# A change to a kernel

A Trainium2 kernel in raw Bass. Each change is traced through the code before it is run; then its result is given, and at the end why.

## The inputs

From the reference program:

~~~python
D_MODEL = 1024
BATCH = 1
SEQ = 256
DEPTH = 2
N_EVEN = (DEPTH + 1) // 2
N_ODD = DEPTH // 2
A_QK_DIM = 64
A_V_DIM = 2 * A_QK_DIM
A_WIDTH = D_MODEL // 2
A_HEADS = A_WIDTH // A_V_DIM
ROPE_DIM = A_QK_DIM // 4
ROPE_THETA = 500000.0
Q_BLOCK = 128
B_WIDTH = D_MODEL // 2
B_HEADS = 8
B_HEAD_DIM = B_WIDTH // B_HEADS
CONV_WIDTH = 4
LRU_C = 8.0
IN_WIDTH = 3 * A_WIDTH + 2 * B_WIDTH
POOL_WINDOWS = (2, 4, 8, 16)
POOL_GROUPS = len(POOL_WINDOWS)
POOL_GROUP_DIM = D_MODEL // POOL_GROUPS
FFN_DIM = 2816
N_EXPERTS = 8
TOP_K = 2
EXPERT_DIM = 3584
NORM_EPS = 1e-6
SUBLN_EPS = 1e-5
DEPTH_2 = 1
GRID_W = 64
CTX_LEN = 256
CHUNK = 64
F_TINY = 1e-30
DN_HEADS = 4
DN_DK = 128
DN_DV = 128
DN_QK = DN_HEADS * DN_DK
DN_V = DN_HEADS * DN_DV
CONV_K = 3
HG_HEADS = 4
HG_DK = 128
HG_DV = 128
HG_K = HG_HEADS * HG_DK
HG_V = HG_HEADS * HG_DV
N_GROUPS = 4
EXPERTS_PER_GROUP = 8
N_EXPERTS_2 = N_GROUPS * EXPERTS_PER_GROUP
TOP_K_IN_GROUP = 2
D_EXPERT = D_MODEL // 2
MOE_BLOCK = 128
def setup_inputs(seed=0):
    out = dict(first_inputs(seed))
    for name, value in second_inputs(seed + 1).items():
        if name != "x":
            out[name + "_2"] = value
    return out
def setup_inputs(seed=0):
    import zlib
    import numpy as np
    out = dict(_drawn_inputs(seed))
    spreads = {}
    factors = {'rg_ba': 8.0,
     'rg_bx': 8.0,
     'ctx_2': 4.888,
     'c_ctx_2': 8.0,
     'b_ada_2': 3.017,
     'g_mix_2': 8.0,
     'g_ffn_2': 5.401,
     'g_final_2': 7.408,
     'dn_norm_g_2': 8.0,
     'hg_norm_g_2': 8.0,
     'b_router_grp_2': 8.0,
     'b_router_exp_2': 35.772}
    for name, (base, spread) in spreads.items():
        noise = np.random.default_rng([zlib.crc32(name.encode()), seed]).standard_normal(out[name].shape)
        drawn = base * np.exp(spread * noise) if base else spread * noise
        out[name] = jnp.asarray(drawn.astype(out[name].dtype))
    for name, factor in factors.items():
        out[name] = (out[name] * factor).astype(out[name].dtype)
    return out
~~~

## The kernel

This version passes the check below. Parts that the changes do not touch are left out, as marked.

~~~python
import math
from contextlib import ExitStack
import numpy as np
import concourse.bass as bass
from concourse import mybir
F32 = mybir.dt.float32
ALU = mybir.AluOpType
ACT = mybir.ActivationFunctionType
AX = mybir.AxisListType
P = 128
D = 1024
KC = D // P
S = 256
NT = S // P
# ... lines 15 to 18 left out
E1, F1 = 8, 3584
E2, F2 = 32, 512
UW = 512
C1, C2 = 96, 64
NSLOT = 6
SLOT = 4096
# ... lines 25 to 27 left out
C_ID, C_ONE, C_LE, C_GE, C_IOTA = 0, 128, 256, 384, 512
# ... lines 29 to 37 left out
    at, out = 0, {}
# ... lines 39 to 100 left out
        for half in (0, 8):
# ... lines 102 to 105 left out
    s_, t_ = np.arange(S)[:, None], np.arange(S)[None, :]
# ... lines 107 to 110 left out
def build(nc, ins, out):
    ctx = ExitStack()
    with ctx:
        sems, count = {}, {}
        def sem(name):
            if name not in sems:
                sems[name] = ctx.enter_context(nc.semaphore(name))
            return sems[name]
# ... lines 119 to 128 left out
        def inc(name):
            if name not in shared:
                return sem(name)
            k = emitted[name] = emitted.get(name, 0) + 1
            group, value = place[name, k]
            emitted[group] = emitted.get(group, 0) + 1
            assert emitted[group] == value, (name, k)
            return sem(group)
        def at(name, value):
            if name not in shared:
                return sem(name), value
            group, total = place[name, value]
            return sem(group), total
        def sb(name, shape):
            return ctx.enter_context(nc.sbuf_tensor(name, shape, F32))
        ring = sb("ring", [P, NSLOT, SLOT])
        res = sb("res", [P, NT, D])
# ... lines 146 to 155 left out
        ps = ctx.enter_context(nc.psum_tensor("ps", [P, 8, 512], F32))
        def area(off, *dims):
            n = int(np.prod(dims))
            assert off + n <= NAR, (off, dims)
            v = arena[:, off:off + n]
            if len(dims) == 2:
# ... lines 162 to 167 stand in the diff
            n = int(np.prod(dims))
# ... lines 169 to 172 left out
            if len(dims) == 2:
                v = v.rearrange("p (a b) -> p a b", a=dims[0])
# ... lines 175 to 180 stand in the diff
                v = ps[:, b, 0:dims[0] * dims[1]].rearrange("p (a b) -> p a b", a=dims[0])
            return v
        ident = table[:, C_ID:C_ID + P]
        ones = table[:, C_ONE:C_ONE + P]
        tri_le = table[:, C_LE:C_LE + P]
        tri_ge = table[:, C_GE:C_GE + P]
        iota = table[:, C_IOTA:C_IOTA + P]
# ... lines 188 to 196 left out
        def over(ap, n):
            shape = list(ap.shape)
            return ap[..., None].to_broadcast(shape + [n])
# ... lines 200 to 229 left out
        brow = area(4096, D)
# ... lines 231 to 238 stand in the diff
        GcT = area(5632, 2, NT, P)
        ysb = area(6144, D)
# ... lines 241 to 250 left out
        mx1, mx2, dm, e2_, g1_, g2_ = sm(NT), sm(NT), sm(NT), sm(NT), sm(NT), sm(NT)
        i1_ = sm(NT)
        lgt = area(9216, NT, E2)
# ... lines 254 to 256 left out
        seli = area(9536, NT, E2)
        rank = area(9600, NT, E2 + 2)
        comb = area(9700, NT, E2 + 2)
        cmax, rnd, rndt = sm(1), sm(1), sm(1)
        rounds_i = [ctx.enter_context(nc.sbuf_tensor("rounds%d" % i, [P, 1], mybir.dt.int32)) for i in range(2)]
# ... lines 262 to 270 left out
        gsum, gmx, gprob = sm(NT), sm(NT), sm(NT)
# ... lines 272 to 284 left out
        WK = [[area(8192 + 4608 * d + 512 * i, H, P) for i in range(9)] for d in range(2)]
# ... lines 286 to 317 left out
        glrow = area(10240, D)
        wre = area(11264, KC, 36)
# ... lines 320 to 339 stand in the diff
                w = w[0]
# ... lines 341 to 350 left out
        FU = [(u * UW, min(UW, FFN - u * UW)) for u in range(-(-FFN // UW))]
# ... lines 352 to 357 left out
        plan += [("poolw", ins["pool_w"][0].rearrange("g (k p) n -> p (g k) n", p=P), 8, S, ("pool_y", 1))]
# ... lines 359 to 365 stand in the diff
        READ = {"k": ("k_proj", 4), "v": ("v2_proj", 4), "q": ("q_proj", 1), "zd": ("zd_proj", 1), "hq": ("hq_proj", 1),
# ... lines 367 to 369 left out
        plan2 += [("brd", *rows("w_br_dn_2", 0, 4), ("br", 4)), ("brh", *rows("w_br_hg_2", 0, 4), ("br", 8))]
# ... lines 371 to 381 stand in the diff
        def p1_count(s_, d, l):
# ... lines 383 to 393 left out
        def _(sp):
            def load(i, before):
                _, src, k, n, _ = entry(i)
                if before:
                    sp.wait_ge(*at(before[0], before[1]))
                if src is None:
# ... lines 400 to 447 stand in the diff
                            sp.wait_ge(*at("m2_u", need))
                        if part == 2 and need is not None:
                            sp.wait_ge(*at("m2_dn", need))
                        for j in range(2):
# ... lines 452 to 454 left out
                            dst = ring[:, s_, :].rearrange("p (k n) -> p k n", k=KC if part < 2 else 4)
# ... lines 456 to 460 left out
            def overflow_pairs():
                sp.wait_ge(*at("rounds2_ready", 1))
                rounds = sp.value_load(rounds_i[1][0:1, 0:1], min_val=1, max_val=8)
                with sp.If(rounds > 1):
                    sp.wait_ge(*at("m2_dn", PAIRS))
                    with sp.Fori(1, rounds) as r:
                        stream_pairs("x", r * PAIRS, [None] * NSLOT)
                        sp.wait_ge(*at("m2_dn", r * PAIRS + PAIRS))
                        sp.sem_inc(sem("rounds_streamed"), 1)
            before = [None] * NSLOT
            for i in range(len(plan)):
                if i == 1:
                    sp.wait_ge(*at("rows_in", 16 * (len(ROWS_A) + len(ROWS_B))))
                    sp.wait_ge(*at("x_in", 16))
# ... lines 475 to 487 stand in the diff
            stream_pairs("m", 0, before)
            overflow_pairs()
            sp.wait_ge(*at("result", 1))
            sp.dma_start(out[0].rearrange("(t p) d -> p t d", p=P), res[:, :, :]).then_inc(inc("out_stored"), 16)
            sp.wait_ge(*at("out_stored", 16))
        @block.tensor
        def _(pe):
            mm = nc.tensor.matmul
            def take(name):
                i = number[name]
                _, src, k, n, _ = entry(i)
                pe.wait_ge(*at("loaded%d" % (i % NSLOT), 16 * (i // NSLOT + 1)))
                return slot(i, k, n)
            def chain(outp, pairs):
                n = len(pairs)
                for i, (l, r) in enumerate(pairs):
                    last = mm(outp, l, r, start=(i == 0), stop=(i == n - 1))
                return last
# ... lines 506 to 533 left out
            def mlp_up(g, u, j, n, T, hsrc):
                if n >= 4:
                    pe.wait_ge(*at("act_ready", n - 3))
                chain(ps[:, n % 4, 0:T], [(g[:, k, j * P:(j + 1) * P], hsrc[:, k, :]) for k in range(KC)])
# ... lines 538 to 626 stand in the diff
                def gather(g, b):
                    pe.wait_ge(*at("m2_G", R * G_ + g + 1))
                    if not isinstance(g, int):
                        pe.wait_ge(*at("m2_added", (R * G_ + g) * 2 - 1))
                    elif x == "x":
                        pe.wait_ge(*at("m2_added", (R * G_ + g) * 2))
                    for k in range(KC):
                        chain(ps[:, 2 + k // 4, (k % 4) * P:(k % 4 + 1) * P],
                              [(xnA[:, t, k * P:(k + 1) * P], m_G[:, t, :]) for t in range(NT)])
                    for t in range(NT):
                        last = nc.tensor.transpose(ps[:, 7, t * P:(t + 1) * P], m_Gc[:, t, :], ident)
                    last.then_inc(inc("m2_gath"), 1)
                def scatter(k, b):
                    pe.wait_ge(*at("m2_y", R * PAIRS + k + 1))
                    pe.wait_ge(*at("m2_gcT", R * G_ + k + 1))
                    for t in range(NT):
                        for c in range(2):
                            last = mm(ps[:, (6 if t == 0 else 4) + c, :], GcT[:, 1 - b, t, :], ysb[:, c * 512:(c + 1) * 512],
                                      start=True, stop=True)
                        last.then_inc(inc("m2_scat"), 1)
                def pair(p, b):
                    x_ = xgT[:, b, :].rearrange("p (k c) -> p k c", k=KC)
# ... lines 649 to 678 left out
            def routed_pairs():
                pe.wait_ge(*at("sel2_ready", 1))
                E = E2
                mm(ps[:, 7, 0:E], tri_le, seli[:, 0, 0:E], start=True, stop=True)
                chain(ps[:, 7, E:2 * E], [(ones, seli[:, 0, 0:E]), (tri_le, seli[:, 1, 0:E])])
                chain(ps[:, 7, 2 * E:3 * E], [(ones, seli[:, 0, 0:E]), (ones, seli[:, 1, 0:E])]).then_inc(inc("rank2_sum"), 1)
                pe.wait_ge(*at("rounds2_ready", 1))
                pe.sem_inc(sem("m2_y"), 1)
                pairs_round("m", 0)
                rounds = pe.value_load(rounds_i[1][0:1, 0:1], min_val=1, max_val=8)
# ... lines 689 to 708 stand in the diff
            nc.tensor.transpose(ps[:, 7, 128:128 + NB], rowsB[0:NB, :], ident[0:NB, 0:NB]).then_inc(inc("colsT_ready"), 1)
# ... lines 710 to 797 left out
            for n in range(len(chunks) + 1):
# ... lines 799 to 803 left out
                if n >= 1:
                    u, j = chunks[n - 1]
                    d_ = take("fd%d" % u)
# ... lines 807 to 829 left out
            pe.wait_ge(*at("router1_in", 16))
# ... lines 831 to 837 stand in the diff
                chain(ps[:, 4 + m, S:2 * S], [(w[:, k, m * P:(m + 1) * P], hT[:, k, S:2 * S]) for k in range(KC)])
# ... lines 839 to 1101 left out
        def _(ve):
            V = nc.vector
            def done(ins_, name="ve_step"):
                count[name] = count.get(name, 0) + 1
                ins_.then_inc(inc(name), 1)
                ve.wait_ge(*at(name, count[name]))
# ... lines 1108 to 1128 left out
            def top(E, lg_, m, oh):
                done(V.tensor_reduce(m, lg_, AX.X, ALU.max))
                done(V.tensor_tensor(oh, lg_, over(m, E), ALU.is_equal))
# ... lines 1132 to 1147 stand in the diff
                    done(V.tensor_tensor(g1_, g1_, scale, ALU.mult))
                done(V.tensor_tensor(g2_, e2_, g1_, ALU.mult))
                done(V.tensor_tensor(o1, o1, over(g1_, E), ALU.mult))
                done(V.tensor_tensor(o2, o2, over(g2_, E), ALU.mult))
# ... lines 1152 to 1158 stand in the diff
                    done(V.tensor_scalar(rndt, cmax, float(k * C), None, ALU.is_gt))
                    done(V.tensor_tensor(rnd, rnd, rndt, ALU.add))
# ... lines 1161 to 1225 stand in the diff
                def select(g):
# ... lines 1227 to 1235 left out
                def add(k):
                    for t in range(NT):
                        ve.wait_ge(*at("m2_scat", (R * G_ + k) * 2 + t + 1))
                        a_ = facc[:, t, :].rearrange("p (c n) -> p c n", c=2)
                        o = 6 if t == 0 else 4
                        V.tensor_tensor(a_, a_, ps[:, o:o + 2, :], ALU.add).then_inc(inc("m2_added"), 1)
# ... lines 1242 to 1408 left out
            norm(4)
# ... lines 1410 to 1423 stand in the diff
            for t in range(NT):
# ... lines 1425 to 1477 left out
            for s_ in range(4):
# ... lines 1479 to 1510 left out
                for l in range(1, len(LEVELS)):
                    for d in range(2):
                        T, U = WK[d][4], WK[d][5]
# ... lines 1514 to 1653 left out
            for t in range(NT):
# ... lines 1655 to 1661 stand in the diff
                for b in range(2):
# ... lines 1663 to 1676 left out
        def _(ac):
            def act(*a, **k):
                return nc.scalar.activation(*a, **k)
            def done(ins_, name="ac_step"):
                count[name] = count.get(name, 0) + 1
                ins_.then_inc(inc(name), 1)
                ac.wait_ge(*at(name, count[name]))
            def norm(i, src=res, need=None):
# ... lines 1685 to 1688 left out
                done(last, "sumsq")
# ... lines 1690 to 1733 stand in the diff
                    ac.wait_ge(*at("m2_gath", R * G_ + g + 1))
                    act(GcT[:, b, :, :], ps[:, 7, 0:NT * P].rearrange("p (t q) -> p t q", t=NT), ACT.Copy).then_inc(inc("m2_gcT"), 1)
# ... lines 1736 to 1747 left out
            def routed_pairs():
                pairs_round("m", 0)
                rounds = ac.value_load(rounds_i[1][0:1, 0:1], min_val=1, max_val=8)
# ... lines 1751 to 1811 left out
            for n in range(FFN // P):
# ... lines 1813 to 1815 left out
                act(sgb[:, n % 4, :], ps[:, n % 4, 0:256], ACT.Silu).then_inc(inc("sg_ready"), 1)
            norm(2)
            ac.wait_ge(*at("ctx_in", 16))
# ... lines 1819 to 1826 stand in the diff
            done(act(kc, kc, ACT.Silu))
# ... lines 1828 to 1933 left out
            done(act(frow.rearrange("p (a b) -> p a b", a=2), ps[:, 4:6, :], ACT.Copy), "frow_ready")
# ... lines 1935 to 1941 stand in the diff
        def _(po):
            G = nc.gpsimd
            po.dma_start(res[:, :, :], ins["x"][0].rearrange("(t p) d -> p t d", p=P)).then_inc(inc("x_in"), 16)
            po.dma_start(table[:, :], ins["k_table"]).then_inc(inc("table_in"), 16)
            po.dma_start(const1, ins["k_table1"]).then_inc(inc("table1_in"), 16)
# ... lines 1947 to 2022 left out
    arrays, ins = {}, {}
# ... lines 2024 to 2028 left out
        ins[name] = nc.dram_tensor("in_" + name, a.shape, mybir.dt.from_np(a.dtype), kind="ExternalInput").ap()
# ... lines 2030 to 2033 left out
~~~

## The check

Each version is built for the chip and then run in the instruction-level simulator with its race detector on. The run must end, and the outputs must be finite and agree with the reference within bounds. A version can fail by a data race, a semaphore race, a deadlock, NaN or inf, wrong values, a read of memory that it has not written, or a refusal by the build. The simulator fills memory that was never written with NaN and refuses most reads of bytes that still belong to an earlier tile.

## Change 1, to the kernel above

~~~diff
--- before.py
+++ after.py
@@ -162,6 +162,8 @@
                 return v.rearrange("p (a b) -> p a b", a=dims[0])
             if len(dims) == 3:
                 return v.rearrange("p (a b c) -> p a b c", a=dims[0], b=dims[1])
+            if len(dims) == 4:
+                return v.rearrange("p (a b c d) -> p a b c d", a=dims[0], b=dims[1], c=dims[2])
             return v
         taken = [0]
         def sm(*dims):
@@ -175,6 +177,7 @@
             if len(dims) == 3:
                 v = v.rearrange("p (a b c) -> p a b c", a=dims[0], b=dims[1])
             return v
+        flat = ps[:, :, :].rearrange("p b n -> p (b n)")
         def bank(b, *dims):
             v = ps[:, b, :]
             if len(dims) == 2:
@@ -231,8 +234,11 @@
         poolT = area(5120, KC, S)
         rw1 = area(17000, KC, E1)
         xnA = xn
-        m_act = area(12288, 8, P)
-        m_sg = area(2048, 8, P)
+        un_sg = area(2048, 3, P)
+        un_actT = area(12288, 4, 3, 32)
+        un_act = area(12672, 3, P)
+        un_Gc = area(13056, NT, 3, 4, 32)
+        un_GcT = area(13824, 2, NT * 3, P)
         xgT = area(3072, 2, KC * P)
         m_G = area(5120, NT, P)
         m_Gc = area(5376, NT, P)
@@ -320,20 +326,6 @@
         brt = area(11600, 36)
         lg36 = area(11700, NT, 36)
         epsc = sm(1)
-        class Moe:
-            def __init__(self, n, experts, per, U, C, wg, wu, wd, load0):
-                self.n, self.experts, self.per, self.U, self.C, self.load0 = n, experts, per, U, C, load0
-                self.wg, self.wu, self.wd = wg, wu, wd
-                self.E = experts // per
-                self.W = per * C
-                self.chunks = 4 * self.E * U
-            def own(self, c):
-                o = self.C * (c // 4 if self.per > 1 else 0)
-                return slice(o, o + self.C)
-        def moe_sources(moe, e, j):
-            return (moe.wg[e, :, j * UW:(j + 1) * UW].rearrange("(k p) n -> p k n", p=P),
-                    moe.wu[e, :, j * UW:(j + 1) * UW].rearrange("(k p) n -> p k n", p=P),
-                    moe.wd[e, j * UW:(j + 1) * UW, :].rearrange("(k p) n -> p k n", p=P))
         def cols(name, c0, n=512, k=KC):
             w = ins[name]
             if len(w.shape) == 3:
@@ -359,7 +351,8 @@
         while len(plan) % NSLOT:
             plan.append(("pad%d" % len(plan), None, 0, 0, ("down_done", 1)))
         M1 = len(plan)
-        moe1 = Moe(1, E1, 1, F1 // UW, C1, ins["moe_wg"][0], ins["moe_wu"][0], ins["moe_wd"][0], M1)
+        U1 = F1 // UW
+        UNITS = E1 * U1
         number = {e[0]: i for i, e in enumerate(plan)}
         COL = {"k": 512, "v": 1024, "q": 0, "zd": 1536, "hq": 2064, "f0": 2576, "hi": 3600, "f1": 3088, "hz": 4112,
                "gd0": 4624, "gd1": 5136, "gh0": 5648, "gh1": 6160}
@@ -371,11 +364,10 @@
         plan2 += [("wo%d" % i, *cols("w_out_2", 512 * i), ("y2_ready", i + 1)) for i in range(2)]
         while len(plan2) % NSLOT:
             plan2.append(("padb%d" % len(plan2), None, 0, 0, ("y2_ready", 1)))
-        P2 = M1 + 3 * moe1.E * moe1.U
+        P2 = M1 + 3 * UNITS
         M2 = P2 + len(plan2)
         number.update({e[0]: P2 + i for i, e in enumerate(plan2)})
         PAIRS = E2 // 2
-        moe2 = Moe(2, E2, 2, 1, C2, ins["w_exp_gate_2"][0], ins["w_exp_up_2"][0], ins["w_exp_down_2"][0], M2)
         def entry(i):
             return plan[i] if i < M1 else plan2[i - P2]
         TILE = ((2, 3, 0, 1), (3, 2, 1, 0))
@@ -400,48 +392,39 @@
                     sp.sem_inc(sem("loaded%d" % (i % NSLOT)), 16)
                 else:
                     sp.dma_start(slot(i, k, n), src).then_inc(inc("loaded%d" % (i % NSLOT)), 16)
-            def load_unit(moe, x, e, j, par, gu, dn):
-                for t, src in enumerate(moe_sources(moe, e, j)):
-                    need = (gu, gu, dn)[t]
-                    if isinstance(need, tuple):
-                        sp.wait_ge(*at(need[0], need[1]))
-                    elif need is not None:
-                        sp.wait_ge(*at("m%d_%s" % (moe.n, "dn" if t == 2 else "gu"), need))
-                    s_ = 3 * par + t
-                    dst = ring[:, s_, :].rearrange("p (k n) -> p k n", k=KC if t < 2 else 4)
-                    sp.dma_start(dst, src).then_inc(inc("%sloaded%d" % ("" if x == "m" else "x%d_" % moe.n, s_)), 16)
-            def stream(moe, x, R, first):
-                per = 2 * moe.U
-                def unit(p, w):
-                    v = p * per + w
-                    e, j = 2 * p + w // moe.U, w % moe.U
-                    load_unit(moe, x, e, j, w % 2, R + 4 * v - 4, R + 4 * v)
-                for w in range(per):
-                    if w < 2:
-                        for t, src in enumerate(moe_sources(moe, w // moe.U, w % moe.U)):
-                            s_ = 3 * w + t
+            def stream_units(x, R, first):
+                def load(e, w, j, up, down):
+                    for t, (name, k) in enumerate((("moe_wg", KC), ("moe_wu", KC), ("moe_wd", 4))):
+                        s_ = 3 * (w % 2) + t
+                        if up is None:
                             if first[s_]:
                                 sp.wait_ge(*at(first[s_][0], first[s_][1]))
-                            dst = ring[:, s_, :].rearrange("p (k n) -> p k n", k=KC if t < 2 else 4)
-                            sp.dma_start(dst, src).then_inc(inc("%sloaded%d" % ("" if x == "m" else "x%d_" % moe.n, s_)), 16)
-                    else:
-                        unit(0, w)
-                with sp.Fori(1, moe.E // 2) as p:
-                    for w in range(per):
-                        unit(p, w)
-            def overflow(moe):
-                sp.wait_ge(*at("rounds%d_ready" % moe.n, 1))
-                N = moe.chunks
-                rounds = sp.value_load(rounds_i[moe.n - 1][0:1, 0:1], min_val=1, max_val=8)
+                        elif t < 2:
+                            sp.wait_ge(*at("m1_up", up))
+                        else:
+                            sp.wait_ge(*at("m1_dn", down))
+                        src = ins[name][0][e, :, j * UW:(j + 1) * UW] if t < 2 else ins[name][0][e, j * UW:(j + 1) * UW, :]
+                        sp.dma_start(ring[:, s_, :].rearrange("p (k n) -> p k n", k=k), src.rearrange("(k p) n -> p k n", p=P))\
+                            .then_inc(inc("%sloaded%d" % ("" if x == "m" else "x1_", s_)), 16)
+                for w in range(2 * U1):
+                    n = R * UNITS + w - 1
+                    load(w // U1, w, w % U1, n if w >= 2 else None, n)
+                with sp.Fori(1, E1 // 2) as p:
+                    for w in range(2 * U1):
+                        n = R * UNITS + 2 * U1 * p + w - 1
+                        load(2 * p + w // U1, w, w % U1, n, n)
+            def overflow_units():
+                sp.wait_ge(*at("rounds1_ready", 1))
+                rounds = sp.value_load(rounds_i[0][0:1, 0:1], min_val=1, max_val=8)
                 with sp.If(rounds > 1):
-                    sp.wait_ge(*at("m%d_dn" % moe.n, N + 4))
+                    sp.wait_ge(*at("m1_dn", UNITS))
                     with sp.Fori(1, rounds) as r:
-                        stream(moe, "x", r * N, [None] * NSLOT)
-                        sp.wait_ge(*at("m%d_dn" % moe.n, r * N + N + 4))
+                        stream_units("x", r, [None] * NSLOT)
+                        sp.wait_ge(*at("m1_dn", r * UNITS + UNITS))
                         sp.sem_inc(sem("rounds_streamed"), 1)
             def stream_pairs(x, R, first):
                 def load_pair(p, need):
-                    for part, w in enumerate((moe2.wg, moe2.wu, moe2.wd)):
+                    for part, w in enumerate([ins[n][0] for n in ("w_exp_gate_2", "w_exp_up_2", "w_exp_down_2")]):
                         if part == 0 and need is not None:
                             sp.wait_ge(*at("m2_g", need))
                         if part == 1 and need is not None:
@@ -475,13 +458,9 @@
                     sp.wait_ge(*at("table_in", 16))
                 load(i, before[i % NSLOT])
                 before[i % NSLOT] = plan[i][4]
-            stream(moe1, "m", 0, before)
-            overflow(moe1)
-            def tail_of(moe):
-                n = moe.chunks
-                g_, d_ = "m%d_gu" % moe.n, "m%d_dn" % moe.n
-                return [(g_, n - 4), (g_, n - 4), (d_, n), (g_, n), (g_, n), (d_, n + 4)]
-            before = tail_of(moe1)
+            stream_units("m", 0, before)
+            overflow_units()
+            before = [("m1_up", UNITS - 1), ("m1_up", UNITS - 1), ("m1_dn", UNITS - 1), ("m1_up", UNITS), ("m1_up", UNITS), ("m1_dn", UNITS)]
             for i in range(P2, M2):
                 load(i, before[i % NSLOT])
                 before[i % NSLOT] = entry(i)[4]
@@ -538,89 +517,84 @@
                 last = chain(ps[:, n % 4, 256:256 + T], [(u[:, k, j * P:(j + 1) * P], hsrc[:, k, :]) for k in range(KC)])
                 last.then_inc(inc("gu_ready"), 1)
                 return last
-            def moe_round(moe, x, R):
-                C, U, E = moe.W, moe.U, moe.E
-                N = moe.chunks
-                nm = "m%d_" % moe.n
-                ld = "" if x == "m" else "x%d_" % moe.n
-                ld0 = moe.load0 // NSLOT if x == "m" else (R - 1) * (E * U // 2)
+            def units_round(x, R):
+                ld = "" if x == "m" else "x1_"
+                ld0 = M1 // NSLOT if x == "m" else (R - 1) * (UNITS // 2)
+                G_ = E1 + 1
                 def gather(g, b):
-                    pe.wait_ge(*at(nm + "G", R * (E + 1) + g + 1))
-                    pe.wait_ge(*at(nm + "added", R * (E + 1) + g))
+                    pe.wait_ge(*at("m1_G", R * G_ + g + 1))
+                    if isinstance(g, int) and x == "x":
+                        pe.wait_ge(*at("m1_added", (R * G_ + g) * 2))
                     for k in range(KC):
-                        chain(ps[:, 2 + k // 4, (k % 4) * C:(k % 4 + 1) * C],
-                              [(xnA[:, t, k * P:(k + 1) * P], m_G[:, t, 0:C]) for t in range(NT)])
+                        chain(ps[:, 5 + k // 4, (k % 4) * C1:(k % 4 + 1) * C1],
+                              [(xnA[:, t, k * P:(k + 1) * P], m_G[:, t, 0:C1]) for t in range(NT)])
                     for t in range(NT):
-                        last = nc.tensor.transpose(ps[0:C, 6, t * P:(t + 1) * P], m_Gc[:, t, 0:C], ident)
-                    last.then_inc(inc(nm + "gath"), 1)
+                        for r in range(3):
+                            i = 3 * t + r
+                            to = ps[:, 7, i * P:(i + 1) * P] if i < 4 else ps[:, 1 + i, 4 * C1:512]
+                            last = nc.tensor.transpose(to, un_Gc[:, t, r, :, :].rearrange("p q s -> p (q s)"), ident)
+                    last.then_inc(inc("m1_gath"), 1)
                 def scatter(k, b):
-                    pe.wait_ge(*at(nm + "y", R * E + k + 1))
-                    pe.wait_ge(*at(nm + "gcT", R * (E + 1) + k + 1))
-                    pe.wait_ge(*at(nm + "xg", R * (E + 1) + k + 1))
+                    pe.wait_ge(*at("m1_y", R * E1 + k + 1))
+                    pe.wait_ge(*at("m1_gcT", R * G_ + k + 1))
                     for t in range(NT):
-                        for c in range(2):
-                            last = mm(ps[:, (6 if t == 0 else 2) + c, :], GcT[0:C, 1 - b, t, :], ysb[0:C, c * 512:(c + 1) * 512],
-                                      start=True, stop=True)
-                        last.then_inc(inc(nm + "scat"), 1)
-                def expert(e, b, v, half):
-                    par0 = (b * U) % 2
-                    n0 = R * N + 4 * v
-                    x_ = xgT[:, b, 0:KC * C].rearrange("p (k c) -> p k c", k=KC)
-                    pe.wait_ge(*at(nm + "xg", R * (E + 1) + e + 1))
-                    def where(c, q):
-                        j = c // 4
-                        return (par0 + j) % 2, half + q + (par0 + j) // 2
-                    def up(c, q=0):
-                        par, hf = where(c, q)
-                        if c % 4 == 0:
-                            for s_ in (3 * par, 3 * par + 1):
-                                pe.wait_ge(*at("%sloaded%d" % (ld, s_), (ld0 + hf) * 16 + 16))
-                        pe.wait_ge(*at(nm + "act", n0 + 8 * q + c + 3))
-                        for half_, s_ in ((0, 3 * par), (1, 3 * par + 1)):
-                            w = ring[:, s_, :].rearrange("p (k n) -> p k n", k=KC)
-                            last = chain(ps[:, c % 2, 256 * half_:256 * half_ + C],
-                                         [(w[:, k, (c % 4) * P:(c % 4 + 1) * P], x_[:, k, :]) for k in range(KC)])
-                        last.then_inc(inc(nm + "gu"), 1)
-                    def down(c, q=0):
-                        par, hf = where(c, q)
-                        if c % 4 == 0:
-                            pe.wait_ge(*at("%sloaded%d" % (ld, 3 * par + 2), (ld0 + hf) * 16 + 16))
-                        pe.wait_ge(*at(nm + "act", n0 + 8 * q + c + 5))
-                        w = ring[:, 3 * par + 2, :].rearrange("p (k n) -> p k n", k=4)
-                        for h_ in range(2):
-                            last = mm(ps[0:C, 4 + h_, :], m_act[:, c % (4 * moe.per), 0:C], w[:, c % 4, h_ * 512:(h_ + 1) * 512],
-                                      start=(c == 0), stop=(c == 4 * U - 1))
-                        last.then_inc(inc(nm + "dn"), 1)
+                        for r in range(3):
+                            for q in range(4):
+                                last = mm(ps[:, 4 + q, t * S:(t + 1) * S], un_GcT[32 * q:32 * q + 32, 1 - b, 3 * t + r, :],
+                                          ysb[32 * q:32 * q + 32, r * S:(r + 1) * S], start=(r == 0), stop=(r == 2))
+                        last.then_inc(inc("m1_scat"), 1)
+                def expert(e, b, n0, h0):
+                    x_ = xgT[:, b, 0:KC * C1].rearrange("p (k c) -> p k c", k=KC)
+                    def up(j):
+                        w = b * U1 + j
+                        par = w % 2
+                        for s_ in (3 * par, 3 * par + 1):
+                            pe.wait_ge(*at("%sloaded%d" % (ld, s_), (ld0 + h0 + w // 2) * 16 + 16))
+                        gu = ring[:, 3 * par:3 * par + 2, :].rearrange("p m (k n) -> p m k n", k=KC)
+                        for r in range(3):
+                            for k in range(KC):
+                                for q in range(4):
+                                    last = mm(flat[32 * q:32 * q + 32, S * r:S * r + S], x_[:, k, 32 * r:32 * r + 32],
+                                              gu[:, :, k, q * P:(q + 1) * P], start=(k == 0), stop=(k == KC - 1))
+                        last.then_inc(inc("m1_up"), 1)
+                    def turn(j):
+                        pe.wait_ge(*at("m1_act", n0 + j + 1))
+                        for r in range(3):
+                            last = nc.tensor.transpose(ps[:, 2, r * P:(r + 1) * P], un_act[:, r, :], ident)
+                        last.then_inc(inc("m1_T"), 1)
+                    def down(j):
+                        w = b * U1 + j
+                        s_ = 3 * (w % 2) + 2
+                        pe.wait_ge(*at("%sloaded%d" % (ld, s_), (ld0 + h0 + w // 2) * 16 + 16))
+                        pe.wait_ge(*at("m1_aT", n0 + j + 1))
+                        if j == 0:
+                            pe.wait_ge(*at("m1_added", (R * G_ + e) * 2 + 2))
+                        d_ = ring[:, s_, :].rearrange("p (k n) -> p k n", k=4)
+                        for c in range(4):
+                            for r in range(3):
+                                for q in range(4):
+                                    last = mm(flat[32 * q:32 * q + 32, 3 * 512 + S * r:3 * 512 + S * r + S], un_actT[:, c, r, :],
+                                              d_[:, c, q * S:(q + 1) * S], start=(j == 0 and c == 0 and r != 1),
+                                              stop=(j == U1 - 1 and c == 3), skip_group_check=True)
+                        last.then_inc(inc("m1_dn"), 1)
+                    pe.wait_ge(*at("m1_xg", R * G_ + e + 1))
                     up(0)
                     scatter(e, b)
-                    if U == 2:
-                        for c in range(7):
-                            if c == 6:
-                                gather(e + 1, 1 - b)
-                            up(c + 1)
-                            down(c)
-                    else:
-                        for c in range(4):
-                            up(c + 1)
-                            down(c)
-                        with pe.Fori(0, (U - 3) // 2) as q:
-                            for c in range(4, 12):
-                                up(c + 1, q)
-                                down(c, q)
-                        for c in range(4 * U - 8, 4 * U - 1):
-                            if c == 4 * U - 2:
-                                gather(e + 1, 1 - b)
-                            up(c + 1)
-                            down(c)
-                    down(4 * U - 1)
+                    turn(0)
+                    for j in range(1, U1):
+                        up(j)
+                        down(j - 1)
+                        turn(j)
+                    gather(e + 1, 1 - b)
+                    down(U1 - 1)
                 gather(0, 0)
-                with pe.Fori(0, E // 2) as p:
+                with pe.Fori(0, E1 // 2) as p:
                     for b in range(2):
-                        expert(2 * p + b, b, 2 * U * p + U * b, U * p + (b * U) // 2)
-                scatter(E, 0)
+                        expert(2 * p + b, b, R * UNITS + 2 * U1 * p + U1 * b, U1 * p)
+                scatter(E1, 0)
             def pairs_round(x, R):
                 ld = "" if x == "m" else "x2_"
-                ld0 = moe2.load0 // NSLOT if x == "m" else (R - 1) * PAIRS
+                ld0 = M2 // NSLOT if x == "m" else (R - 1) * PAIRS
                 G_ = PAIRS + 1
                 def weights(s_, k):
                     return ring[:, s_, :].rearrange("p (k n) -> p k n", k=k)
@@ -689,20 +663,19 @@
                 with pe.If(rounds > 1):
                     with pe.Fori(1, rounds) as r:
                         pairs_round("x", r)
-            def routed(moe):
-                pe.wait_ge(*at("sel%d_ready" % moe.n, 1))
-                E = moe.experts
+            def routed_units():
+                pe.wait_ge(*at("sel1_ready", 1))
+                E = E1
                 mm(ps[:, 7, 0:E], tri_le, seli[:, 0, 0:E], start=True, stop=True)
                 chain(ps[:, 7, E:2 * E], [(ones, seli[:, 0, 0:E]), (tri_le, seli[:, 1, 0:E])])
-                chain(ps[:, 7, 2 * E:3 * E], [(ones, seli[:, 0, 0:E]), (ones, seli[:, 1, 0:E])]).then_inc(inc("rank%d_sum" % moe.n), 1)
-                pe.wait_ge(*at("rounds%d_ready" % moe.n, 1))
-                pe.sem_inc(sem("m%d_dn" % moe.n), 4)
-                pe.sem_inc(sem("m%d_y" % moe.n), 1)
-                moe_round(moe, "m", 0)
-                rounds = pe.value_load(rounds_i[moe.n - 1][0:1, 0:1], min_val=1, max_val=8)
+                chain(ps[:, 7, 2 * E:3 * E], [(ones, seli[:, 0, 0:E]), (ones, seli[:, 1, 0:E])]).then_inc(inc("rank1_sum"), 1)
+                pe.wait_ge(*at("rounds1_ready", 1))
+                pe.sem_inc(sem("m1_y"), 1)
+                units_round("m", 0)
+                rounds = pe.value_load(rounds_i[0][0:1, 0:1], min_val=1, max_val=8)
                 with pe.If(rounds > 1):
                     with pe.Fori(1, rounds) as r:
-                        moe_round(moe, "x", r)
+                        units_round("x", r)
             pe.wait_ge(*at("table_in", 16))
             pe.wait_ge(*at("rows_in", 16 * (len(ROWS_A) + len(ROWS_B))))
             nc.tensor.transpose(ps[:, 7, 0:NA], rowsA[0:NA, :], ident[0:NA, 0:NA])
@@ -831,7 +804,7 @@
             for t in range(NT):
                 last = chain(ps[:, 6, t * E1:(t + 1) * E1], [(hTx[:, k, t * P:(t + 1) * P], rw1[:, k, :]) for k in range(KC)])
             last.then_inc(inc("logits_ready"), 1)
-            routed(moe1)
+            routed_units()
             w = take("k")
             pe.wait_ge(*at("res_ready", 4))
             for m in range(4):
@@ -1132,16 +1105,15 @@
                 done(V.scalar_tensor_tensor(oh, oh, -64.0, iota[:, None, 0:E].to_broadcast([P, NT, E]), ALU.mult, ALU.add))
                 done(V.tensor_reduce(i1_, oh, AX.X, ALU.min))
                 done(V.tensor_tensor(oh, oh, over(i1_, E), ALU.is_equal))
-            def route(moe, lg_, scale):
-                E, C = moe.experts, moe.C
+            def route(i, E, C, lg_, scale):
                 o1, o2, s_ = oh1[:, :, 0:E], oh2[:, :, 0:E], seli[:, :, 0:E]
                 top(E, lg_, mx1, o1)
                 l2 = lgm[:, :, 0:E]
                 done(V.scalar_tensor_tensor(l2, o1, -BIG, lg_, ALU.mult, ALU.add))
                 top(E, l2, mx2, o2)
-                done(V.tensor_tensor(s_, o1, o2, ALU.add), "sel%d_ready" % moe.n)
-                done(V.tensor_tensor(dm, mx2, mx1, ALU.subtract), "top%d_diff" % moe.n)
-                ve.wait_ge(*at("top%d_exp" % moe.n, 1))
+                done(V.tensor_tensor(s_, o1, o2, ALU.add), "sel%d_ready" % i)
+                done(V.tensor_tensor(dm, mx2, mx1, ALU.subtract), "top%d_diff" % i)
+                ve.wait_ge(*at("top%d_exp" % i, 1))
                 done(V.tensor_scalar(g1_, e2_, 1.0, None, ALU.add))
                 done(V.reciprocal(g1_, g1_))
                 if scale is not None:
@@ -1152,7 +1124,7 @@
                 V.memset(comb[:, :, E:E + 2], 0.0)
                 V.memset(rank[:, :, E:E + 2], -1.0)
                 done(V.tensor_tensor(comb[:, :, 0:E], o1, o2, ALU.add))
-                ve.wait_ge(*at("rank%d_sum" % moe.n, 1))
+                ve.wait_ge(*at("rank%d_sum" % i, 1))
                 done(V.tensor_reduce(cmax, ps[:, 7, 2 * E:3 * E], AX.X, ALU.max))
                 done(V.tensor_scalar(rnd, cmax, float(C), 1.0, ALU.is_gt, ALU.add))
                 for k in range(2, -(-S // C)):
@@ -1161,65 +1133,51 @@
                 done(V.tensor_tensor(rank[:, :, 0:E], ps[:, 7, 0:2 * E].rearrange("p (t e) -> p t e", t=NT), s_, ALU.mult))
                 done(V.tensor_scalar(rank[:, :, 0:E], rank[:, :, 0:E], -1.0, None, ALU.add))
                 done(V.memset(ysb, 0.0))
-                done(V.memset(GcT[:, 1, :, :], 0.0))
-                done(V.tensor_copy(rounds_i[moe.n - 1][:, :], rnd), "rounds%d_ready" % moe.n)
-            def moe_round(moe, x, R, acc, copy):
-                C, U, E, W, per = moe.C, moe.U, moe.E, moe.W, moe.per
-                N = moe.chunks
-                nm = "m%d_" % moe.n
+                done(V.memset(un_GcT[:, 1, :, :] if i == 1 else GcT[:, 1, :, :], 0.0))
+                done(V.tensor_copy(rounds_i[i - 1][:, :], rnd), "rounds%d_ready" % i)
+            def units_round(x, R, copy):
+                G_ = E1 + 1
                 def select(g):
                     for t in range(NT):
-                        for j in range(per):
-                            o, e = C * j, (slice(per * g + j, per * g + j + 1) if isinstance(g, int) else bass.ds(per * g + j, 1))
-                            V.tensor_scalar(m_G[:, t, o:o + C], iota[:, 0:C], rank[:, t, e], None, ALU.is_equal)
-                            last = V.tensor_scalar(m_Gc[:, t, o:o + C], iota[:, 0:C], rank[:, t, e], comb[:, t, e], ALU.is_equal, ALU.mult)
-                    last.then_inc(inc(nm + "G"), 1)
+                        e = slice(g, g + 1) if isinstance(g, int) else bass.ds(g, 1)
+                        V.tensor_scalar(m_G[:, t, 0:C1], iota[:, 0:C1], rank[:, t, e], None, ALU.is_equal)
+                        spread = iota[:, 0:C1].rearrange("p (r s) -> p r s", r=3)[:, :, None, :].to_broadcast([P, 3, 4, 32])
+                        last = V.tensor_scalar(un_Gc[:, t, :, :, :], spread, rank[:, t, e], comb[:, t, e], ALU.is_equal, ALU.mult)
+                    last.then_inc(inc("m1_G"), 1)
                 def gathered(g, b):
-                    ve.wait_ge(*at(nm + "gath", R * (E + 1) + g + 1))
-                    copy(xgT[:, b, 0:KC * W].rearrange("p (k c) -> p k c", k=KC)).then_inc(inc(nm + "xg"), 1)
-                def act(n, c):
-                    i, own = c % (4 * per), moe.own(c)
-                    ve.wait_ge(*at(nm + "sg", n + 1))
-                    ve.wait_ge(*at(nm + "dn", n + 1))
-                    V.tensor_tensor(m_act[:, i, own], m_sg[:, i, own], ps[:, i % 2, 256 + own.start:256 + own.stop], ALU.mult)\
-                        .then_inc(inc(nm + "act"), 1)
+                    ve.wait_ge(*at("m1_gath", R * G_ + g + 1))
+                    copy(xgT[:, b, 0:KC * C1].rearrange("p (k c) -> p k c", k=KC)).then_inc(inc("m1_xg"), 1)
                 def add(k):
                     for t in range(NT):
-                        ve.wait_ge(*at(nm + "scat", (R * (E + 1) + k) * 2 + t + 1))
-                        for c in range(2):
-                            last = V.tensor_tensor(acc[:, t, c * 512:(c + 1) * 512], acc[:, t, c * 512:(c + 1) * 512],
-                                                   ps[:, (6 if t == 0 else 2) + c, :], ALU.add)
-                    last.then_inc(inc(nm + "added"), 1)
+                        ve.wait_ge(*at("m1_scat", (R * G_ + k) * 2 + t + 1))
+                        a_ = res[:, t, :].rearrange("p (q n) -> p q n", q=4)
+                        V.tensor_tensor(a_, a_, ps[:, 4:8, t * S:(t + 1) * S], ALU.add).then_inc(inc("m1_added"), 1)
+                up_ = flat[:, 0:3 * S].rearrange("p (r m n) -> p r m n", r=3, m=2)[:, :, 1, :]
                 select(0)
                 gathered(0, 0)
-                with ve.Fori(0, E // 2) as p:
+                with ve.Fori(0, E1 // 2) as p:
                     for b in range(2):
                         e = 2 * p + b
-                        n0 = R * N + 4 * U * e
+                        n0 = R * UNITS + 2 * U1 * p + U1 * b
                         select(e + 1)
-                        act(n0, 0)
-                        add(e)
-                        for c in range(1, 4 * per):
-                            act(n0 + c, c)
-                        if per == 1:
-                            with ve.Fori(1, U) as j:
-                                for c in range(4):
-                                    act(n0 + 4 * j + c, c)
+                        for j in range(U1):
+                            ve.wait_ge(*at("m1_sg", n0 + j + 1))
+                            V.tensor_tensor(un_act, un_sg, up_, ALU.mult).then_inc(inc("m1_act"), 1)
+                            if j == 0:
+                                add(e)
                         gathered(e + 1, 1 - b)
-                add(E)
-            def routed(moe, acc, copy):
-                done(V.memset(m_act, 0.0))
-                ve.sem_inc(sem("m%d_act" % moe.n), 4)
-                moe_round(moe, "m", 0, acc, copy)
-                ve.wait_ge(*at("m%d_added" % moe.n, moe.E + 1))
-                rounds = ve.value_load(rounds_i[moe.n - 1][0:1, 0:1], min_val=1, max_val=8)
+                add(E1)
+            def routed_units(copy):
+                units_round("m", 0, copy)
+                ve.wait_ge(*at("m1_added", 2 * E1 + 2))
+                rounds = ve.value_load(rounds_i[0][0:1, 0:1], min_val=1, max_val=8)
                 with ve.If(rounds > 1):
                     with ve.Fori(1, rounds) as r:
-                        V.tensor_scalar(rank[:, :, 0:moe.experts + moe.per], rank[:, :, 0:moe.experts + moe.per], -float(moe.C), None, ALU.add).then_inc(inc("x%d_rank" % moe.n), 1)
-                        V.memset(ysb, 0.0).then_inc(inc("x%d_rank" % moe.n), 1)
-                        ve.wait_ge(*at("x%d_rank" % moe.n, 2 * r))
-                        moe_round(moe, "x", r, acc, copy)
-                        ve.wait_ge(*at("m%d_added" % moe.n, (r + 1) * (moe.E + 1)))
+                        V.tensor_scalar(rank[:, :, 0:E1 + 1], rank[:, :, 0:E1 + 1], -float(C1), None, ALU.add).then_inc(inc("x1_rank"), 1)
+                        V.memset(ysb, 0.0).then_inc(inc("x1_rank"), 1)
+                        ve.wait_ge(*at("x1_rank", 2 * r))
+                        units_round("x", r, copy)
+                        ve.wait_ge(*at("m1_added", (r + 1) * (2 * E1 + 2)))
                         ve.sem_inc(sem("rounds_added"), 1)
             def pairs_round(x, R, copy):
                 G_ = PAIRS + 1
@@ -1410,14 +1368,14 @@
             norm_copy(2, colA("ln_ffn_odd", 0, 8))
             ve.wait_ge(*at("logits_ready", 1))
             done(V.tensor_copy(lgt[:, :, 0:E1], ps[:, 6, 0:NT * E1].rearrange("p (t e) -> p t e", t=NT)))
-            route(moe1, lgt[:, :, 0:E1], None)
+            route(1, E1, C1, lgt[:, :, 0:E1], None)
             gain = colA("ln_ffn_odd", 0, 8)
             def copy1(x_):
-                C = moe1.W
+                C = C1
                 for b in range(2):
-                    last = V.tensor_tensor(x_[:, 4 * b:4 * b + 4, :], bank(2 + b, 4, C), over(gain[:, 4 * b:4 * b + 4], C), ALU.mult)
+                    last = V.tensor_tensor(x_[:, 4 * b:4 * b + 4, :], bank(5 + b, 4, C), over(gain[:, 4 * b:4 * b + 4], C), ALU.mult)
                 return last
-            routed(moe1, res, copy1)
+            routed_units(copy1)
             done(V.memset(lams[:, 7:8], 0.0), "res_ready")
             norm(5)
             ve.wait_ge(*at("fgrow_in", 16))
@@ -1655,7 +1613,7 @@
                 last = V.tensor_tensor(lgt[:, t, :].rearrange("p (g e) -> p g e", g=4), lg36[:, t, 4:36].rearrange("p (g e) -> p g e", g=4),
                                        over(goh[:, t, :], 8), ALU.add)
             done(last)
-            route(moe2, lgt, gprob)
+            route(2, E2, C2, lgt, gprob)
             done(V.memset(facc, 0.0))
             def copy2(x_):
                 C = P
@@ -1690,44 +1648,37 @@
                 ac.wait_ge(*at("ms_ready", i + 1))
                 done(act(lnv, ms, ACT.Ln))
                 done(act(rstd, lnv, ACT.Exp, scale=-0.5), "rstd_ready")
-            def route(moe):
-                ac.wait_ge(*at("top%d_diff" % moe.n, 1))
-                done(act(e2_, dm, ACT.Exp), "top%d_exp" % moe.n)
-                ac.wait_ge(*at("rounds%d_ready" % moe.n, 1))
-            def moe_round(moe, x, R):
-                C, U, E = moe.W, moe.U, moe.E
-                N = moe.chunks
-                nm = "m%d_" % moe.n
-                def silu(n, c):
-                    i, own = c % (4 * moe.per), moe.own(c)
-                    ac.wait_ge(*at(nm + "gu", n + 1))
-                    ac.wait_ge(*at(nm + "act", n + 1))
-                    act(m_sg[:, i, own], ps[:, i % 2, own], ACT.Silu).then_inc(inc(nm + "sg"), 1)
+            def route(i):
+                ac.wait_ge(*at("top%d_diff" % i, 1))
+                done(act(e2_, dm, ACT.Exp), "top%d_exp" % i)
+                ac.wait_ge(*at("rounds%d_ready" % i, 1))
+            def units_round(x, R):
+                G_ = E1 + 1
                 def turned(g, b):
-                    ac.wait_ge(*at(nm + "gath", R * (E + 1) + g + 1))
-                    act(GcT[0:C, b, :, :], ps[0:C, 6, 0:NT * P].rearrange("p (t q) -> p t q", t=NT), ACT.Copy).then_inc(inc(nm + "gcT"), 1)
+                    ac.wait_ge(*at("m1_gath", R * G_ + g + 1))
+                    act(un_GcT[:, b, 0:4, :].rearrange("p i q -> p (i q)"), ps[:, 7, :], ACT.Copy)
+                    act(un_GcT[:, b, 4:6, :], ps[:, 5:7, 4 * C1:512], ACT.Copy).then_inc(inc("m1_gcT"), 1)
+                gate = flat[:, 0:3 * S].rearrange("p (r m n) -> p r m n", r=3, m=2)[:, :, 0, :]
                 turned(0, 0)
-                with ac.Fori(0, E // 2) as p:
+                with ac.Fori(0, E1 // 2) as p:
                     for b in range(2):
                         e = 2 * p + b
-                        n0 = R * N + 4 * U * e
-                        if moe.per == 1:
-                            with ac.Fori(0, U) as j:
-                                for i in range(4):
-                                    silu(n0 + 4 * j + i, i)
-                        else:
-                            for c in range(4 * U):
-                                silu(n0 + c, c)
+                        n0 = R * UNITS + 2 * U1 * p + U1 * b
+                        for j in range(U1):
+                            ac.wait_ge(*at("m1_up", n0 + j + 1))
+                            act(un_sg, gate, ACT.Silu).then_inc(inc("m1_sg"), 1)
+                            ac.wait_ge(*at("m1_T", n0 + j + 1))
+                            act(un_actT.rearrange("p c r s -> p r c s"), ps[:, 2, 0:3 * P].rearrange("p (r c s) -> p r c s", r=3, c=4), ACT.Copy)\
+                                .then_inc(inc("m1_aT"), 1)
                         turned(e + 1, 1 - b)
-                        ac.wait_ge(*at(nm + "dn", n0 + 4 * U + 4))
-                        act(ysb[0:C, 0:512], ps[0:C, 4, :], ACT.Copy)
-                        act(ysb[0:C, 512:D], ps[0:C, 5, :], ACT.Copy).then_inc(inc(nm + "y"), 1)
-            def routed(moe):
-                moe_round(moe, "m", 0)
-                rounds = ac.value_load(rounds_i[moe.n - 1][0:1, 0:1], min_val=1, max_val=8)
+                        ac.wait_ge(*at("m1_dn", n0 + U1))
+                        act(ysb[:, 0:3 * S], flat[:, 3 * 512:3 * 512 + 3 * S], ACT.Copy).then_inc(inc("m1_y"), 1)
+            def routed_units():
+                units_round("m", 0)
+                rounds = ac.value_load(rounds_i[0][0:1, 0:1], min_val=1, max_val=8)
                 with ac.If(rounds > 1):
                     with ac.Fori(1, rounds) as r:
-                        moe_round(moe, "x", r)
+                        units_round("x", r)
             def pairs_round(x, R):
                 G_ = PAIRS + 1
                 def turned(g, b):
@@ -1819,8 +1770,8 @@
             norm(3, cres, ("poolT_copied", 1))
             ac.wait_ge(*at("hTc_ready", 1))
             norm(4, res, ("res_ready", 3))
-            route(moe1)
-            routed(moe1)
+            route(1)
+            routed_units()
             norm(5, res, ("res_ready", 4))
             norm(6, res, ("res_ready", 5))
             ac.wait_ge(*at("kc_conv", 1))
@@ -1935,7 +1886,7 @@
             gdf = oh2[:, :, 0:4]
             ac.wait_ge(*at("grp_shift", 1))
             done(act(gdf, gdf, ACT.Exp), "grp_exp")
-            route(moe2)
+            route(2)
             routed_pairs()
             norm(8, res, ("res_ready", 7))
         @block.gpsimd
~~~

### Trace

1. Hunks, in the diff's order.
- `area` gains a four-dimension case, and `flat` views the 8 PSUM banks as 4096 columns.
- `m_act` and `m_sg` give way to `un_sg`, `un_actT`, `un_act`, `un_Gc`, `un_GcT`.
- The `Moe` class goes. `U1` = 7 and `UNITS` = 56.
- SP: `stream_units` and `overflow_units`, waiting on `m1_up` and `m1_dn`.
- PE: `units_round`, with up in banks 0-1, turn in bank 2, down in banks 3-4, gather in banks 5-7, scatter in banks 4-7.
- Vector: `route` takes plain arguments; new `select`, `gathered`, `add`. `copy1` reads banks 5-6.
- Scalar: `turned`, the Silu, the un_actT copy, the ysb copy.

2. Arena: `un_sg` 2048-2432, `un_actT` 12288-12672, `un_act` 12672-13056, `un_Gc` 13056-13824 (2·3·4·32 = 768), `un_GcT` 13824-15360. These do not overlap each other, xgT (3072-5120) or ysb (6144-7168). `rw1` at 17000 shows the arena reaches past 15360. Whether hidden code keeps something live at 13312-15360 is left out.

3. Ring. Unit w fills slots 3·(w%2)+t. At p=0, w=2 the load waits `m1_up` ≥ 1 and `m1_dn` ≥ 1, so unit 0 has released its slots. At p=1, w=0, n = 13 and unit 12 is the old occupant. At p=3, w=13, n = 55 releases unit 53. PE waits `(ld0 + h0 + w // 2) * 16 + 16`; four trips of seven fills give 28 per slot, matching P2 = M1+168 over six slots. Before up(w) PE has issued down(w-2), so SP can advance. No cycle.

4. Up. For r=0..2, outputs are columns 0-255, 256-511 and 512-767, in the four partition quadrants. In bank 0, r=1 starts after r=0 has finished all k, so clearing written bits loses nothing. The moving operand is 2×128 columns and the output 256, inside one bank. Bank 0 is rewritten by up(j+1) only after turn(j) waits `m1_act`, and the multiply behind that had waited `m1_sg`. Both readers are finished.

5. Down. Does r=1 lacking `start` lose its first value? At j=0, c=0, r=0 clears bank 3 in quadrant q; r=1 then finds columns 256-511 clear and overwrites. r=2 starts bank 4. Later c and j accumulate. The start expression closes this. Bank 4 was last used by scatter, and `m1_added` ≥ (R·9+e)·2+2 releases it.

6. Values. `un_act` partition 32q+s, block r, holds slot 32r+s and hidden column 128q+n. Its transpose is reordered to `[c, r, s]`, and down reads `un_actT[:, c, r, :]` with `d_[:, c, ...]`. ysb partition 32q+s, block r, is slot 32r+s, output columns 256q onward. `un_Gc` repeats its weights over q, so scatter contracts matching slots. Finite and right.

7. Buffer reuse. un_sg is rewritten after up(j+1), which follows `m1_act`(j). un_act is rewritten after up(j+1), which PE completes after turn(j). Bank 2 is rewritten by turn(j+1) after down(j) has waited `m1_aT`. ysb is memset, then rewritten after down(6), behind scatter(e). `un_GcT[:, 1]` is memset before scatter(0,0) reads it. Counts: `m1_y` starts at 1 by PE, and scatter(8) needs 9; `m1_added` reaches 18. All agree.

8. Row tiles in scatter. K=32 operands start at 32q, and PE writes from different row tiles of one tiling mode may not meet unordered in one bank and quadrant. The output is `ps[:, 4 + q, ...]`, so row tile q always has bank 4+q; r and t revisit the same row tile. This closes for PE against PE.

9. PE against Vector in scatter. For t=0, r=2, q=3 the last matmul increments `m1_scat`, giving 1 for expert 0. PE then continues with t=1 without a wait, writing `ps[:, 4 + q, t * S:(t + 1) * S]`, columns 256-511 of banks 4-7, all 128 partitions. Vector's add(0), t=0, waits for `(R * G_ + k) * 2 + t + 1` = 1 and reads `ps[:, 4:8, t * S:(t + 1) * S]`, columns 0-255 of the same banks 4-7. Does anything hold PE's t=1 until that read ends? The next wait that mentions `m1_added` is in `down(0)`, after both halves of scatter and `turn(0)`. Nothing does.
The bytes differ, but the Trainium skill's PSUM page says a TensorE write and a VectorE read in one bank and quadrant collide even at disjoint columns, and that the hardware does not arbitrate. The removed code put t=0 in banks 6-7 and t=1 in banks 2-3, so this overlap is new. Twelve matmuls of 256 columns follow the increment, against a 1024-element read.

10. Is add(e) late enough to miss t=1? Vector does act(0) before add(e). PE issues scatter right after up(0), so Silu and the multiply may run during scatter. That can delay t=0's read, perhaps past t=1. No semaphore requires it. For the last `add(E1)`, no act stands in front: Vector has finished gathered(8) and waits on `m1_scat` itself, so the read begins as PE starts t=1. The overlap there depends on no chance delay.

11. Second place. After `m1_gath`, Vector's copy1 reads `bank(5 + b, 4, C)` and Scalar's turned reads bank 7, then `ps[:, 5:7, 4 * C1:512]`. Both wait on the same semaphore and neither on the other, so two engines can read banks 5 and 6 together. The same page includes ScalarE against VectorE reads in the collision. The old copies read banks 2-3 and 6 separately.

12. Remaining: the 32-wide broadcast in `select` uses three free dimensions; every operand is SBUF or PSUM on an engine that may use it; no GpSimd access is added. `rank` and `comb` keep their guarded waits. The shared-semaphore tables are left out and cannot be checked.

13. Weighing. Arithmetic, slot reuse and counts close. Two unordered same-bank accesses remain: scatter t=1 against add t=0 in banks 4-7, strongest in the final scatter, and the paired reads of banks 5-6, which are met first, after gather(0). The forecast is a PSUM bank conflict, with the reservation that disjoint columns would pass a detector that compares bytes only.

Verdict before the run: it fails with a data race (chance of passing: 42 in 100).

### Result

The version failed with a data race.

~~~text
PsumBankConflict: PSUM bank conflict (core 0): Activation READ(ps) and the earlier DVE READ(ps) both use PSUM bank 5, partitions 0-31, and nothing orders them: the earlier instruction is DVE instruction #222 and engine Activation is only synchronized with DVE instructions through #221.
Prior Instruction I-9836 : DVE TensorTensor wait:S[m1_gath]>=1 out=[dt.float32@arena_set+3072:[[18700, 128], [1, 384]]] in=[dt.float32@ps_set+2560:[[4096, 128], [1, 384]], dt.float32@pA_set+57:[[65, 128], [1, 4], [0, 96]]] op=AluOpType.mult 
Current Instruction I-11894 : ACT Activation out=[dt.float32@arena_set+14336:[[18700, 128], [1, 256]]] in=[dt.float32@ps_set+2944:[[4096, 128], [512, 2], [1, 128]], 0, 1, 0] func=ActivationFunctionType.Copy  update:S[m1_gcT]++1
~~~

## Trying a fix

Step 11 found it: DVE #222 is `copy1` on `bank(5 + b, 4, C)` for b = 0, I-11894 is `turned` on `ps[:, 5:7, 4 * C1:512]`, both behind `m1_gath` alone. `turned` must wait for `m1_xg`. Steps 9 and 10 need `add` behind both scatter halves.

~~~diff
--- before.py
+++ after.py
@@ -1150,5 +1150,5 @@
                 def add(k):
                     for t in range(NT):
-                        ve.wait_ge(*at("m1_scat", (R * G_ + k) * 2 + t + 1))
+                        ve.wait_ge(*at("m1_scat", (R * G_ + k) * 2 + 2))
                         a_ = res[:, t, :].rearrange("p (q n) -> p q n", q=4)
                         V.tensor_tensor(a_, a_, ps[:, 4:8, t * S:(t + 1) * S], ALU.add).then_inc(inc("m1_added"), 1)
@@ -1658,4 +1658,5 @@
                     ac.wait_ge(*at("m1_gath", R * G_ + g + 1))
                     act(un_GcT[:, b, 0:4, :].rearrange("p i q -> p (i q)"), ps[:, 7, :], ACT.Copy)
+                    ac.wait_ge(*at("m1_xg", R * G_ + g + 1))
                     act(un_GcT[:, b, 4:6, :], ps[:, 5:7, 4 * C1:512], ACT.Copy).then_inc(inc("m1_gcT"), 1)
                 gate = flat[:, 0:3 * S].rearrange("p (r m n) -> p r m n", r=3, m=2)[:, :, 0, :]
~~~

Scalar now reads banks 5 and 6 after `copy1`, and `m1_gcT` then also covers Vector's read before `scatter(E1, 0)`. Vector adds only when PE has written both halves, and `down(0)` still waits for both adds. Neither wait closes a cycle: `gathered` needs only `m1_gath`, and scatter needs nothing from its own add. The risk left is a further fault behind this one, in the row or column tiles or in left-out arena users. Chance of passing: 76 in 100.

The patched version passed the check.

The pass confirms that the reported read pair is ordered. The second hunk was not tested alone, and the patched version was not run on a chip. It cures the fault, giving up the overlap of Scalar's second copy with `copy1` and of add t=0 with scatter t=1. "`turned` must wait" and "need `add` behind both" are too strong: Scalar could read first, with a `m1_xg` wait added before `scatter(E1, 0)`, and PE could wait between the halves.

## Why change 1 failed

The rule is per bank and quadrant, two reads included, whichever columns they touch. The run's message applies it, and the Trainium skill's PSUM page states it. The kernel before the change released two engines with one semaphore too, but its copy read banks 2-3 and its `turned` bank 6. On a chip the page's measurements give `PSUM_COLLISION` and mostly wrong data for readers that overlap in time; how far these two overlap is not run.

The trace in hindsight. Step 11 decided it: it names the reported pair, banks and missing wait, and step 13 rightly puts it before the scatter.

Step 3 is false at "At p=3, w=13, n = 55 releases unit 53": n = 14·3 + 13 - 1 = 54; the unit being loaded is 55. The slot still closes, because 54 increments of `m1_up` cover units 0 to 53.

The message settles step 13's reservation about a detector "that compares bytes only": disjoint columns were refused. It does not name steps 9 and 10's pair, scatter t=1 against add t=0 in banks 4-7; that conflict was not run alone. In the patched version both of Vector's adds wait for `(R * G_ + k) * 2 + 2`, so neither reads before both halves are written. The next scatter's increments cannot race with that wait: within a round PE issues them after `down(0)` has waited for both adds, and between rounds after `gather(0)` has waited for `m1_added`.

Step 13's count of two unordered accesses is one short. In the failing version the last `scatter(E1, 0)` waits for `m1_y` and `m1_gcT` but not for `m1_xg`, so no printed wait holds its writes to banks 5 and 6 behind Vector's reads in `gathered(E1)`. The removed `scatter` had waited for its `xg` count. The wait added in `turned` closes that pair too, because `m1_gcT` now rises only after `m1_xg`; that conflict was not run alone either.

Step 2 left later arena users open and step 12 the shared-semaphore tables, both in left-out lines.

To carry over. When a change moves results between PSUM banks, list every engine that reads or writes each bank and quadrant, and find what orders each pair of accesses on two different engines. Disjoint columns, or two reads released by one semaphore, do not make the pair safe.
